# A change to a kernel

A Trainium2 kernel in raw Bass. Each change is traced through the code before it is run; then its result is given, and at the end why.

## The inputs

From the reference program:

~~~python
D_MODEL = 1024
BATCH = 1
SEQ = 512
DEPTH = 1
DEC_BATCH = 1
DEC_SEQ = 32
PAST_LEN = 128
CHUNK = 64
QBLOCK = 128
H_D = 4
DK_D = 64
DV_D = 128
H_R = 4
DK_R = 128
DV_R = 128
MIX_WIDTH = H_D * DV_D + H_R * DV_R
IN_COLS = 2 * H_D * 2 * DK_D + H_D * DV_D + 2 * H_R * DK_R + 2 * H_R * DV_R
N_MEM = 256
H_X = 4
HD_X = D_MODEL // H_X
PEER_HEADS = 8
N_KEYS = 128
N_EXPERTS = N_KEYS * N_KEYS
PEER_TOPK = 16
D_KEY = 256
PEER_BLOCK = 256
EPS = 1e-6
kernel_name = 'hybrid_diffattn_retnet_peer_stream_step'
_drawn_inputs = setup_inputs
def setup_inputs(seed: int = 0) -> dict:
    key = jax.random.key(seed)
    ks = jax.random.split(key, 32)
    nrm = lambda k, shape, s: jax.random.normal(k, shape, jnp.float32) * s
    gain = lambda k, shape: 1.0 + 0.01 * jax.random.normal(k, shape, jnp.float32)
    return {
        'x_prompt': nrm(ks[0], (BATCH, SEQ, D_MODEL), 1.0),
        'x_sample': nrm(ks[1], (DEC_BATCH, DEC_SEQ, D_MODEL), 1.0),
        'mem_prompt': nrm(ks[2], (BATCH, N_MEM, D_MODEL), 1.0),
        'cache_da_k': nrm(ks[3], (DEPTH, DEC_BATCH, PAST_LEN, H_D, 2, DK_D), 1.0),
        'cache_da_v': nrm(ks[4], (DEPTH, DEC_BATCH, PAST_LEN, H_D, DV_D), 1.0),
        'state_ret': nrm(ks[5], (DEPTH, DEC_BATCH, H_R, DK_R, DV_R), 1.0),
        'cache_mem_k': nrm(ks[6], (DEPTH, DEC_BATCH, N_MEM, H_X, HD_X), 1.0),
        'cache_mem_v': nrm(ks[7], (DEPTH, DEC_BATCH, N_MEM, H_X, HD_X), 1.0),
        'g_mix': gain(ks[8], (DEPTH, D_MODEL)),
        'w_in': nrm(ks[9], (DEPTH, D_MODEL, IN_COLS), D_MODEL ** -0.5),
        'lam_q1': nrm(ks[10], (DEPTH, DK_D), 0.1),
        'lam_k1': nrm(ks[11], (DEPTH, DK_D), 0.1),
        'lam_q2': nrm(ks[12], (DEPTH, DK_D), 0.1),
        'lam_k2': nrm(ks[13], (DEPTH, DK_D), 0.1),
        'g_da': gain(ks[14], (DEPTH, H_D, DV_D)),
        'g_ret': gain(ks[15], (DEPTH, H_R, DV_R)),
        'w_out': nrm(ks[16], (DEPTH, MIX_WIDTH, D_MODEL), MIX_WIDTH ** -0.5),
        'g_cross': gain(ks[17], (DEPTH, D_MODEL)),
        'g_mem': gain(ks[18], (DEPTH, D_MODEL)),
        'w_xq': nrm(ks[19], (DEPTH, D_MODEL, D_MODEL), D_MODEL ** -0.5),
        'w_xk': nrm(ks[20], (DEPTH, D_MODEL, D_MODEL), D_MODEL ** -0.5),
        'w_xv': nrm(ks[21], (DEPTH, D_MODEL, D_MODEL), D_MODEL ** -0.5),
        'w_xo': nrm(ks[22], (DEPTH, D_MODEL, D_MODEL), D_MODEL ** -0.5),
        'g_ffn': gain(ks[23], (DEPTH, D_MODEL)),
        'w_pq': nrm(ks[24], (DEPTH, D_MODEL, PEER_HEADS * D_KEY), D_MODEL ** -0.5),
        'peer_k1': nrm(ks[25], (DEPTH, PEER_HEADS, N_KEYS, D_KEY // 2), (D_KEY // 2) ** -0.5),
        'peer_k2': nrm(ks[26], (DEPTH, PEER_HEADS, N_KEYS, D_KEY // 2), (D_KEY // 2) ** -0.5),
        'peer_u': nrm(ks[27], (DEPTH, N_EXPERTS, D_MODEL), D_MODEL ** -0.5),
        'peer_v': nrm(ks[28], (DEPTH, N_EXPERTS, D_MODEL), PEER_HEADS ** -0.5),
        'g_final': gain(ks[29], (D_MODEL,)),
    }
def setup_inputs(seed=0):
    import zlib
    import numpy as np
    out = dict(_drawn_inputs(seed))
    spreads = {}
    factors = {'g_mix': 2.877,
     'lam_q1': 5.719,
     'g_da': 19.953,
     'g_ret': 5.601,
     'g_cross': 8.0,
     'g_mem': 5.785,
     'g_ffn': 29.264,
     'g_final': 34.167,
     'cache_da_k': 7.273,
     'cache_da_v': 8.0}
    for name, (base, spread) in spreads.items():
        noise = np.random.default_rng([zlib.crc32(name.encode()), seed]).standard_normal(out[name].shape)
        drawn = base * np.exp(spread * noise) if base else spread * noise
        out[name] = __import__('jax').numpy.asarray(drawn.astype(out[name].dtype))
    for name, factor in factors.items():
        out[name] = (out[name] * factor).astype(out[name].dtype)
    return out
~~~

## The kernel

This version passes the check below. Parts that the changes do not touch are left out, as marked.

~~~python
from contextlib import ExitStack
import numpy as np
import concourse.bass as bass
from concourse import mybir
ALU = mybir.AluOpType
ACT = mybir.ActivationFunctionType
AX_X = mybir.AxisListType.X
F32 = mybir.dt.float32
F32R = mybir.dt.float32r
BF16 = mybir.dt.bfloat16
U32 = mybir.dt.uint32
P = 128
D = 1024
C = D // P
TP, TS = 512, 32
T = TP + TS
HT = T // 2
TILES = [(0, 128), (128, 128), (256, 128), (384, 128), (512, 32)]
NT = len(TILES)
HEADS = 4
DK = 64
PAST = 128
CHUNK = 64
MEM = 256
# ... lines 25 to 32 left out
NPAR = 8
QD, KD, VD, QR, KR, VR, GR = range(7)
NB_IN = 7
MK, MV, XQ = 0, 2, 4
NB_X = 6
SLOTS = 7
# ... lines 39 to 41 left out
def block_number(i, b):
    return i * 7 + {QD: 0, KD: 1, VD: 2, KR: 3, QR: 4, VR: 5, GR: 6}[b]
# ... lines 44 to 48 left out
S_QR, S_MK0, S_KR, S_MK1, S_VR, S_GR, S_MV0 = range(7)
S_MV1, S_QD, S_KD, S_VD = range(4)
# ... lines 51 to 56 left out
NG = TS
# ... lines 58 to 79 left out
STEPS = P // KG
# ... lines 81 to 95 left out
        self.eng, self.sem, self.here = eng, sem, 0
# ... lines 97 to 99 left out
    def link(self, ins):
        ins.then_inc(self.sem, 1)
        self.here += 1
        self.eng.wait_ge(self.sem, self.here)
def encoder_step(nc, d):
    with ExitStack() as whole:
        def sem(name):
            return whole.enter_context(nc.semaphore(name))
        plan = Plan(nc, nc.sbuf_base)
        xT = plan.place("xT", [P, C, T])
        sq = plan.place("sq", [P, 2, T])
        sq_sum = plan.place("sq_sum", [P, T])
        rms = plan.place("rms", [P, T])
        ident = plan.place("ident", [P, P])
        ones = plan.place("ones", [P, P])
        eps = plan.place("eps", [P, 2])
        gains = plan.place("gains", [P, 5, C])
        par = plan.place("par", [P, HEADS, NPAR])
        iota = plan.place("iota", [P, P])
        table = plan.place("table", [P, 1])[:]
        lam_in = plan.place("lam_in", [P, 4, DK])
        lam = plan.place("lam", [P, 4])
        rcol = plan.place("rcol", [P, NT])
        wring = plan.place("wring", [P, SLOTS, C, P])
        bank = [whole.enter_context(nc.psum_tensor(f"bank{b}", [P, 512], F32)) for b in range(8)]
        x_landed = [sem(f"x_landed{p}") for p in range(4)]
        const_landed = sem("const_landed")
        w_landed = [sem(f"w_landed{s}") for s in range(SLOTS)]
        sq_ready, sq_used, rms_ready = sem("sq_ready"), sem("sq_used"), sem("rms_ready")
        sums_ready = sem("sums_ready")
        h_ready = sem("h_ready")
# ... lines 131 to 136 stand in the diff
        in_done, in_taken = sem("in_done"), sem("in_taken")
        cache_landed = sem("cache_landed")
        s_ready, s_taken, max_ready, e_ready = sem("s_ready"), sem("s_taken"), sem("max_ready"), sem("e_ready")
        a_ready, at_ready, at_taken, pv_ready, pv_taken = (
# ... lines 141 to 151 left out
        mem_landed = sem("mem_landed")
# ... lines 153 to 161 left out
        hi_ready, lo_ready = sem("hi_ready"), sem("lo_ready")
# ... lines 163 to 187 left out
        hs = [halves.place(n, [P, C, T], F32R) for n in ("h_hi", "h_lo")]
        us01 = [halves.place(n, [P, 2, C, P], F32R) for n in ("u_hi", "u_lo")]
        front = Plan(nc, halves.end)
        def fr(name, shape, dt=F32):
            return front.place(name, shape, dt)
        dist = fr("dist", [P, TP])
        dist_s = fr("dist_s", [P, PAST + TS])
# ... lines 195 to 197 left out
        memT = fr("memT", [P, C, MEM])
        memn = fr("memn", [P, C, MEM])
        hp = fr("hp", [P, NPAR])
        qdT, kdT, qrT, krT, grT = (fr(n, [P, T]) for n in ("qdT", "kdT", "qrT", "krT", "grT"))
        vd, vr, kn = (fr(n, [P, NT, P]) for n in ("vd", "vr", "kn"))
        ck, cv, st_in = fr("ck", [P, PAST]), fr("cv", [P, P]), fr("st_in", [P, P])
        S = fr("S", [P, 2, 2, TP])
# ... lines 205 to 207 left out
        sqo = fr("sqo", [P, T])
        rmo = fr("rmo", [P, T])
        qs = fr("qs", [P, T])
        im = fr("im", [P, TP + TS])
        st = fr("st", [P, NT, P])
        ro = fr("ro", [P, T])
        mkT, mv = fr("mkT", [P, 2, MEM]), fr("mv", [P, 2, MEM])
        cmk, cmv = fr("cmk", [P, 2, MEM]), fr("cmv", [P, 2, MEM])
        xqT = fr("xqT", [P, 2, T])
# ... lines 217 to 222 stand in the diff
        assert over_mem.end <= front.start_of["kdT"]
        over_values = Plan(nc, front.start_of["vd"])
        third = [over_values.place(n, [P, C, P], F32R) for n in ("third_hi", "third_lo")]
        assert over_values.end <= front.start_of["cv"]
        over_mixed = Plan(nc, front.start_of["mixedT"])
        first_vd = [over_mixed.place(n, [P, C, P], F32R) for n in ("vd_hi", "vd_lo")]
        assert over_mixed.end <= front.start_of["memT"]
# ... lines 230 to 313 left out
        assert over_h.end <= after_hs.start_of["acc"] + 4 * (NB - 1) * D
        block = whole.enter_context(nc.Block())
        def half(h):
# ... lines 317 to 323 stand in the diff
        H_FINAL = C
# ... lines 325 to 331 stand in the diff
        MIXED_BANK = {(0, 0): 0, (0, 1): 1, (1, 0): 2, (1, 1): 3}
        CROSS_BANK = {(0, 0): 0, (0, 1): 1, (1, 0): 7, (1, 1): 3}
        UNITS_AT = {0: (0, 3), ("turn", 0): (3, 3), ("values", 0): (3, 5), ("values", 1): (5, 8),
                    2: (8, 12), 3: (12, 16), ("turn", 4): (16, 18)}
        OUTPUT_DONE = {(0, 0): 1, (1, 0): 2, (0, 1): 3, (1, 1): 4}
        def made(i, u):
            return i * TURN + (U_FIRST + u + 1)
        def room(i, u):
            return i * TURN + (U_FIRST + u + 1)
        def in_sbuf(i, u):
            return i * TURN + (U_FIRST + u + 3)
# ... lines 343 to 356 left out
        def _(sp):
            for s in (*act_stored, kd_stored, mk_stored, mv_stored):
                sp.sem_inc(s, 16)
            for s in (vd_stored, st_stored):
                sp.sem_inc(s, 32)
            def load_x(q):
                sp.dma_start(xT[:, 2 * q:2 * q + 2], d["x"][:, 2 * q:2 * q + 2]).then_inc(x_landed[q], 16)
            def weights(slot, src):
                sp.dma_start(wring[:, slot], src).then_inc(w_landed[slot], 16)
            def turn_weights(h, b, slot):
                weights(slot, d["w_in"][h, b])
            sp.dma_start(gains[:], d["gains"]).then_inc(gains_landed, 16)
            load_x(0)
            turn_weights(0, QD, S_QD)
# ... lines 371 to 392 stand in the diff
            def store_differential(h, keys, values):
                after(scaled, keys)
                sp.dma_start(d["kd_out"][h], kdT[:]).then_inc(kd_stored, 16)
                after(in_taken, values)
# ... lines 397 to 403 stand in the diff
                sp.dma_start(d["mv_out"][i], mv[:]).then_inc(mv_stored, 16)
            def store_states(i):
                after(st_ready, i + 1)
                sp.dma_start(d["st_out"][i, 0], st[:, 3]).then_inc(st_stored, 16)
                sp.dma_start(d["st_out"][i, 1], st[:, 4]).then_inc(st_stored, 16)
            def split(n):
                after(lo_ready, n + 1)
            def clear(n):
                sp.dma_start(gate_zeros[n],
                             zeros[:][:, None, :].to_broadcast([P, ZROW // ZW, ZW])).then_inc(zero_landed, 16)
            split(block_number(0, QD))
# ... lines 415 to 422 stand in the diff
                split(block_number(i, KR))
                turn_weights(i + 1, KD, S_KD)
                clear(i * 12 + 0)
                split(block_number(i, QR))
                weights(S_MV1, d["w_x"][i, MV + 1])
                clear(i * 12 + 1)
                after(in_done, made(i, U_MK0))
                turn_weights(i + 1, QD, S_QD)
                clear(i * 12 + 2)
                split(block_number(i, VR))
                turn_weights(i + 1, VR, S_VR)
                clear(i * 12 + 3)
                split(block_number(i, GR))
                turn_weights(i + 1, GR, S_GR)
# ... lines 437 to 443 stand in the diff
                clear(i * 12 + 6)
                split(block_number(i + 1, KD))
                turn_weights(i + 1, KR, S_KR)
                clear(i * 12 + 7)
                after(in_done, made(i, U_MV))
                weights(S_MV0, d["w_x"][i + 1, MV])
# ... lines 450 to 455 stand in the diff
                weights(S_MK1, d["w_x"][i + 1, MK + 1])
                clear(i * 12 + 10)
                clear(i * 12 + 11)
                store_states(i)
                after(ro_ready, i + 1)
                head_cache(i + 1)
                store_differential(i + 1, scaled_of(i, S_OF_KD), in_sbuf(i, U_VDT + 1))
# ... lines 463 to 467 left out
            sp.wait_ge(in_done, made(last, U_MK0))
            weights(1, d["w_out"][0])
            sp.wait_ge(in_done, made(last, U_MK1))
            weights(3, d["w_out"][2])
            store_memory_keys(last)
            sp.wait_ge(in_done, made(last, U_MV + 1))
# ... lines 474 to 481 left out
            def memory_keys(h):
                sp.dma_start(mkT[:], d["mk_out"][h]).then_inc(mk_landed, 16)
            def cached_keys(h):
                sp.dma_start(cmk[:], d["cache_mem_k"][h]).then_inc(cmk_landed, 16)
            def memory_values(h):
                sp.dma_start(mv[:], d["mv_out"][h]).then_inc(mv_landed, 16)
# ... lines 488 to 574 left out
            def weighed_tile(g, j, table, nxt):
                made_low(g, j, False)
                sp.sem_inc(passed, 1)
# ... lines 578 to 596 left out
            def second_tiles(q, nxt):
                for j in range(GROUP):
                    sp.wait_ge(low_ready, q * GROUP + (KEYS + j + 1 - POOL_TILES))
                    sp.sem_inc(passed, 1)
# ... lines 601 to 614 left out
            def reload_group(used, g, p):
                sp.wait_ge(wf_ready, used * GROUP + GROUP)
                sp.sem_inc(passed, 1)
# ... lines 618 to 623 left out
            for c in range(0, C, 2):
                sp.wait_ge(h_ready, H_FINAL + c + 2)
# ... lines 626 to 629 left out
        def _(pool):
            def low(n, slot, dst, hi):
                pool.wait_ge(hi_ready, n + 1)
                pool.tensor_tensor(dst, wring[:, slot], hi.bitcast(F32), ALU.subtract).then_inc(lo_ready, 1)
            def low_block(n, raw, slot):
                low(n, raw, us[1][slot], us[0][slot])
            def low_mixed(first, chunks, to):
                for k, c in enumerate(chunks):
                    pool.wait_ge(mixed_high, first + k + 1)
                    pool.tensor_tensor(to[1][:, c], mixedT[:, c], to[0][:, c].bitcast(F32),
                                       ALU.subtract).then_inc(mixed_low, 1)
# ... lines 641 to 647 stand in the diff
                of_head(i, VR)
                of_head(i, GR)
                for b in (QD, KD, VD, KR, QR):
                    of_head(i + 1, b)
            of_head(HEADS - 1, VR)
            of_head(HEADS - 1, GR)
# ... lines 654 to 656 left out
            for b in range(C):
# ... lines 658 to 660 left out
                elif b == 2:
                    pool.wait_ge(first_high, 1)
                    c = MIXED_LAST[1]
                    pool.tensor_tensor(hs[1][:, c, half(0)], mixedT[:, c, half(0)],
                                       hs[0][:, c, half(0)].bitcast(F32), ALU.subtract).then_inc(first_low, 1)
# ... lines 666 to 724 left out
            for k in range(KG):
                to, src = slice(NG * k, NG * k + NG), slice(STEPS * k, STEPS * k + STEPS)
                pool.dma_start(eidx[to, P:NROWS], eu[0:NG, src]).then_inc(shuf_landed, 16)
                pool.dma_start(gk[to, P:NROWS], gk_of[0:NG, src]).then_inc(shuf_landed, 16)
                pool.dma_start(aidx[to, P:NROWS], au[0:NG, src]).then_inc(shuf_landed, 16)
# ... lines 730 to 744 left out
            for n, c in enumerate(SQ_POOLED):
                pool.wait_ge(sq_ready, C * NORM_FINAL + c + 1)
# ... lines 747 to 752 left out
        def _(pe):
            def norm_sums(k):
                pe.wait_ge(sq_used, C * (k + 1) + 2)
                if k:
                    pe.wait_ge(rms_ready, k)
                pe.matmul(bank[6][:, 0:HT], ones[:], sq_sum[:, 0:HT], start=True, stop=True)
# ... lines 759 to 767 stand in the diff
                pe.matmul(bank[7][:, 0:P], zeros[:, 0:P], zeros[:, 0:P], start=True, stop=True)
            def passes(out, whi, wlo, xhi, xlo, first, last):
                pe.matmul(out, whi, xhi, start=first, stop=False)
                pe.matmul(out, whi, xlo, start=False, stop=False)
                return pe.matmul(out, wlo, xhi, start=False, stop=last)
            def halves_ready(n):
                pe.wait_ge(hi_ready, n + 1)
                pe.wait_ge(lo_ready, n + 1)
# ... lines 776 to 787 left out
            def project(i, b, free, first=0):
                halves_ready(block_number(i, b))
                for h in range(2):
                    pe.wait_ge(in_taken, free + h)
                    for c in range(C):
                        m = product(bank[(first + h) % 2][:, 0:HT], HALF_SLOT[b], c, h, c == 0, c == C - 1)
                    m.then_inc(in_done, 1)
            def turn_values(values, free):
                pe.wait_ge(scaled, values)
                pe.wait_ge(in_taken, free)
# ... lines 798 to 801 left out
                m.then_inc(in_done, 2)
            def memory_keys(i, to, slot):
# ... lines 804 to 806 left out
                m.then_inc(in_done, 1)
            def memory_values(i, b, slot, turn):
                pe.wait_ge(w_landed[slot], turn)
                pe.wait_ge(in_taken, room(i, U_MV + b))
# ... lines 811 to 814 left out
                m.then_inc(in_done, 1)
            def scores(i, t):
                q0, rows = TILES[t]
                pe.wait_ge(s_taken, i * NT + t + 1)
                if t == 4:
                    pe.wait_ge(cache_landed, (i + 1) * 48)
                    pe.sem_inc(passed, 1)
# ... lines 822 to 832 left out
            def turn(i, t):
# ... lines 834 to 836 left out
                if t == 4:
                    pe.sem_inc(passed, 1)
# ... lines 839 to 862 left out
            def mixer_turn(i, last):
# ... lines 864 to 875 left out
                pe.wait_ge(in_taken, room(i, U_MK1))
# ... lines 877 to 891 left out
                pe.wait_ge(in_taken, room(i, U_KT + 1))
# ... lines 893 to 897 left out
                m.then_inc(in_done, 2)
# ... lines 899 to 905 left out
                pe.wait_ge(in_taken, in_sbuf(i, U_KT + 1))
# ... lines 907 to 942 left out
            def begin_chunk(n, c):
# ... lines 944 to 949 left out
                for h in range(2):
                    m = product(bank[2 * n + h][:, 0:HT], n, c, h, c == 0, c == C - 1)
                    if c == C - 1:
                        m.then_inc(in_done, 1)
            begin_chunk(0, 0)
            begin_chunk(0, 1)
            begin_chunk(1, 0)
            begin_chunk(1, 1)
# ... lines 958 to 976 stand in the diff
                    product(bank[to[b, h]][:, 0:HT], b, c, h, c == 0, False, of)
            def output_projection(n, taken, done, of):
                for b in range(2, C):
# ... lines 980 to 1026 left out
            def cross_head(i, last):
# ... lines 1028 to 1040 left out
                def xturn(t):
# ... lines 1042 to 1044 left out
                    if t == 4:
                        pe.sem_inc(passed, 1)
# ... lines 1047 to 1050 left out
                def xvalues(t):
# ... lines 1052 to 1056 left out
                    if t == 4:
                        pe.wait_ge(cmv_landed, i * 16 + 16)
                        pe.sem_inc(passed, 1)
# ... lines 1060 to 1105 left out
            def unit(n, j, h, slot):
                pe.wait_ge(unit_taken, n * 2 + (h + 1))
                out = bank[(2 * j + h + 2) % 4][:, 0:HT]
                for c in range(C):
                    m = product(out, slot, c, h, c == 0, c == C - 1)
                m.then_inc(unit_done, 1)
# ... lines 1112 to 1143 left out
            def first_products(g, j, pooled):
                pe.wait_ge(hi_ready, g * GROUP + (FRONT + NPQ + j + 1))
                if pooled:
                    pe.wait_ge(lo_ready, g * GROUP + (FRONT + NPQ + j + 1))
# ... lines 1148 to 1208 left out
            pe.wait_ge(sq_used, C * NORM_FINAL + 2 + C - len(SQ_POOLED))
            pe.wait_ge(rms_ready, NORM_FINAL)
            for t in range(TP // P):
                m = pe.matmul(bank[6][:, t:t + 1], sq_sum[:, t * P:(t + 1) * P], ones[:, 0:1], start=False, stop=t == TP // P - 1)
            m.then_inc(sums_ready, 1)
            pe.wait_ge(sf_ready, 1)
            pe.matmul(bank[1][:, 0:NG], ones[:], sf[:], start=True, stop=True).then_inc(sums_s_ready, 1)
# ... lines 1216 to 1220 left out
        def _(act):
            def squares(chunk, src, n, parity):
                act.wait_ge(sq_used, chunk + 1)
                act.activation(sq[:, parity, 0:n], src, ACT.Square).then_inc(sq_ready, 1)
            def roots(k):
                if k == NORM_FFN:
                    act.wait_ge(xq_ready, 2 * HEADS)
                elif k == NORM_CROSS:
                    act.wait_ge(scaled, scaled_of(HEADS - 1, S_OF_GR))
                act.wait_ge(sums_ready, k + 1)
# ... lines 1231 to 1240 stand in the diff
            LOADS = {QD: (32, 16), KD: (32, 16), VD: (32, 16), QR: (32, 16), KR: (32, 32),
                     VR: (16, 16), GR: (16, 16)}
            def high_of_head(i, b):
                per_head, first = LOADS[b]
                split_high(RAW_SLOT[b], i * per_head + first, HALF_SLOT[b])
            def high_mixed(c, to=hs):
                act.activation(to[0][:, c], mixedT[:, c], ACT.Copy).then_inc(mixed_high, 1)
            def out_high(slot, landed, b):
                act.wait_ge(w_landed[slot], landed)
                act.activation(out_halves(b)[0], wring[:, slot], ACT.Copy).then_inc(hi_ready, 1)
# ... lines 1251 to 1255 left out
            def output_highs(k, taken, done, blocks, to):
                for m in range(C):
# ... lines 1258 to 1262 left out
                    act.activation(to[0][:, m], xT[:, m], ACT.Copy, scale=gains[:, k, m:m + 1]).then_inc(xh_ready, 1)
                    squares(C * k + m, xT[:, m], T, m % 2)
            for s, n in ((in_taken, 2), (at_taken, 1), (ro_copied, 1), (drms_ready, 1), (xe_ready, 1),
                         (x_taken, 2), (xt_taken, 1),
                         (unit_taken, 4), (sc_taken, 1)):
                act.sem_inc(s, n)
            act.wait_ge(sq_used, 2)
            act.activation(table, table, ACT.Sqrt)
            def high_of_x(c):
                act.activation(hs[0][:, c], xT[:, c], ACT.Copy, scale=gains[:, NORM_MIX, c:c + 1]).then_inc(xh_ready, 1)
            def high_part(b, part, done):
                act.activation(us[0][HALF_SLOT[b]][:, part], wring[:, RAW_SLOT[b], part], ACT.Copy).then_inc(done, 1)
            act.wait_ge(gains_landed, 16)
            for q in range(C // 2):
                act.wait_ge(x_landed[q], 16)
                high_of_x(2 * q)
                high_of_x(2 * q + 1)
                if q == 0:
                    for b in (QD, KD):
# ... lines 1282 to 1293 stand in the diff
            def unit_T(n, dst, fn=ACT.Copy, scale=1.0, first=0):
                for h in range(2):
                    unit(n + h, dst[:, half(h)], bank[(first + h) % 2][:, 0:HT], fn, scale)
            def unit_rows(n, dst):
                unit(n, dst[:, 0:4].rearrange("p t n -> p (t n)"), bank[0][:])
                unit(n + 1, dst[0:TS, 4], bank[1][0:TS, 0:P])
            def mixer_turn(i, last):
# ... lines 1301 to 1336 left out
                unit_rows(made(i, U_VRT), vr)
                exps(3)
                act.wait_ge(mixed_ready, i * 2 + 2)
                unit_T(made(i, U_GR), grT)
                if not last:
                    high_of_head(i + 1, KD)
                else:
# ... lines 1344 to 1351 stand in the diff
                if last:
                    for c in MIXED_EARLY[:3]:
                        high_mixed(c)
# ... lines 1355 to 1359 left out
                act.wait_ge(in_done, made(i, U_KT + 1))
                act.wait_ge(par_ready, i + 1)
                act.activation(kn[:, 0:4].rearrange("p t n -> p (t n)"), bank[0][:], ACT.Copy,
                               scale=hp[:, TAIL:TAIL + 1])
                act.activation(kn[0:TS, 4], bank[1][0:TS, 0:P], ACT.Copy,
                               scale=hp[0:TS, TAIL_S:TAIL_S + 1]).then_inc(in_taken, 2)
# ... lines 1366 to 1369 left out
                act.activation(sqo[:], od[:], ACT.Square).then_inc(dsq_ready, 1)
# ... lines 1371 to 1376 left out
                act.activation(rmo[:, HT:T], bank[7][:, 0:HT], ACT.Sqrt, scale=1.0 / (P * sc2),
                               bias=eps[:, 1:2]).then_inc(drms_ready, 1)
                act.wait_ge(ro_ready, i + 1)
                act.activation(ro[:, 0:TP], bank[2][:], ACT.Copy)
                act.activation(ro[:, TP:T], bank[3][:, 0:TS], ACT.Copy).then_inc(ro_copied, 1)
# ... lines 1382 to 1388 left out
                act.activation(sqo[:], ro[:], ACT.Square).then_inc(dsq_ready, 1)
# ... lines 1390 to 1398 left out
                act.activation(rmo[:, HT:T], bank[7][:, 0:HT], ACT.Sqrt, scale=1.0 / P,
                               bias=eps[:, 0:1]).then_inc(drms_ready, 1)
                if not last:
                    act.wait_ge(vd_stored, i * 32 + 64)
                    unit_rows(made(i, U_VDT), vd)
                    act.activation(table, eps[:, 0:1], ACT.Exp)
                else:
                    for h in range(2):
# ... lines 1407 to 1425 stand in the diff
            with act.Fori(0, HEADS - 1) as i:
                mixer_turn(i, False)
            mixer_turn(HEADS - 1, True)
            output_highs(NORM_CROSS, wo_taken, wo_done, OUT_WO, h2)
            xq_next = (qrT, krT)
            def query_unit(turn, k, first=False):
# ... lines 1432 to 1434 left out
                act.activation(xq_next[b][:, half(h)], out[:, 0:HT], ACT.Copy).then_inc(x_taken, 1)
            def block_after(turn, b):
                split_high(XQ + b, turn * 16 + 16 * (HEADS + 2), b)
            def cross_head(i, last):
                def xexp(t):
                    rows = TILES[t][1]
                    act.wait_ge(xmax_ready, i * NT + (t + 1))
                    act.activation(E[0:rows, t % 2], bank[2 + t % 2][0:rows, 0:MEM], ACT.Exp,
                                   scale=(D // HEADS) ** -0.5, bias=xn[0:rows, t % 2:t % 2 + 1],
                                   accum_out=xr[0:rows, t % 2:t % 2 + 1]).then_inc(xe_ready, 1)
                def xturned(t):
                    rows = TILES[t][1]
                    act.wait_ge(xt_ready, i * NT + (t + 1))
                    act.activation(eT[:].rearrange("p (k n) -> p k n", k=2)[:, :, 0:rows],
                                   bank[4][:, 0:2 * P].rearrange("p (k n) -> p k n", k=2)[:, :, 0:rows],
                                   ACT.Copy).then_inc(xt_taken, 1)
# ... lines 1451 to 1491 left out
            def high(free, slot, landed, dst):
                act.wait_ge(w_landed[slot], landed)
                act.wait_ge(unit_done, free)
                act.activation(dst, wring[:, slot], ACT.Copy).then_inc(hi_ready, 1)
            def gate_exp(unit):
                act.wait_ge(dif_ready, unit + 1)
                mine = gexp[:, slice(*EXP_HEADS[unit])].rearrange("p h t k -> p (h t k)")
                act.activation(mine, mine, ACT.Exp).then_inc(gexp_ready, 1)
            def two_heads(i, first, last):
                for j in range(2):
                    for s in range(2):
# ... lines 1503 to 1513 left out
                        if first and b == 0:
                            roots(NORM_FFN)
                            for rows, t in ((slice(0, P), slice(0, NT - 1)), (slice(0, TS), slice(NT - 1, NT))):
                                a = act.activation(rcol[rows, t], bank[7][rows, HT + t.start:HT + t.stop], ACT.Sqrt,
                                                   scale=1.0 / D, bias=eps[rows, 0:1])
# ... lines 1519 to 1525 left out
                    for t in range(NT - 1):
                        for s in range(2):
                            act.activation(mine[:, s, t], bank[4 + s][:, t * P:(t + 1) * P], ACT.Copy,
                                           scale=rcol[:, t:t + 1])
# ... lines 1530 to 1562 left out
            def w_high(x, s, p):
                act.wait_ge(wf_ready, x + (1 - WEIGHED * GROUP))
                act.activation(w_hi[:, s, 0:ND], wf[:, p], ACT.Copy).then_inc(whi_ready, 1)
            def w_high_made(x):
# ... lines 1567 to 1572 left out
                act.activation(w_hi[:, j, 0:ND], src, ACT.Copy).then_inc(whi_ready, 1)
# ... lines 1574 to 1597 left out
            for c in range(C):
                act.wait_ge(y_taken, c + 1)
                if c < 2:
                    act.wait_ge(sq_used, C * NORM_FINAL + c + 1)
                elif c - 2 in SQ_POOLED:
                    act.wait_ge(sq_pooled, (c - 2) // 2 + 1)
                else:
                    act.wait_ge(sq_used, C * NORM_FINAL + 2 + (c - 1) // 2)
                act.activation(sq[:, c % 2, 0:TP], xT[:, c, 0:TP], ACT.Square).then_inc(sq_ready, 1)
            act.wait_ge(xs_added, 1)
            act.activation(sq_s[:], xT[:, :, TP:T], ACT.Square).then_inc(sqs_ready, 1)
            act.wait_ge(sums_ready, NORM_FINAL + 1)
            act.activation(rms4[:], bank[6][:, 0:TP // P], ACT.Sqrt, scale=1.0 / D, bias=eps[:, 0:1]).then_inc(rms_ready, 1)
            act.wait_ge(sums_s_ready, 1)
            act.activation(rms[:, TP:T], bank[1][:, 0:NG], ACT.Sqrt, scale=1.0 / D,
                           bias=eps[:, 0:1]).then_inc(rms_s_ready, 1)
        @block.vector
        def _(dve):
            step = Steps(dve, vec)
            def add_squares(chunk, n, parity, to=sq_sum):
                dve.wait_ge(sq_ready, chunk + 1)
                dve.tensor_tensor(to[:, 0:n], to[:, 0:n], sq[:, parity, 0:n], ALU.add).then_inc(sq_used, 1)
                dve.wait_ge(sq_used, chunk + 3)
            def no_squares():
                step.link(dve.memset(sq_sum[:], 0))
            def low_of_x(k, highs, c, to):
                dve.wait_ge(xh_ready, highs + c + 1)
                dve.scalar_tensor_tensor(out=to[1][:, c], in0=xT[:, c], scalar=gains[:, k, c:c + 1],
                                         in1=to[0][:, c].bitcast(F32), op0=ALU.mult,
                                         op1=ALU.subtract).then_inc(xl_ready, 1)
            def low_part(b, part, high, done):
                dve.wait_ge(*high)
                dve.tensor_tensor(us[1][HALF_SLOT[b]][:, part], wring[:, RAW_SLOT[b], part],
                                  us[0][HALF_SLOT[b]][:, part].bitcast(F32), ALU.subtract).then_inc(done, 1)
            def scale(tile, filled):
                dve.wait_ge(in_taken, filled)
                dve.tensor_tensor(tile[:], tile[:], rms[:], ALU.mult).then_inc(scaled, 1)
            def scale_values(filled):
                for h in range(2):
                    dve.wait_ge(in_taken, filled + h)
                    dve.tensor_tensor(vT[:, half(h)], vT[:, half(h)], rms[:, half(h)], ALU.mult).then_inc(scaled, 1)
            def low_last(c, high, to):
                dve.wait_ge(mixed_high, high)
                dve.tensor_tensor(to[1][:, c], mixedT[:, c], to[0][:, c].bitcast(F32),
                                  ALU.subtract).then_inc(last_low, 1)
            for s, n in ((s_taken, 1), (pv_taken, 2), (mixed_ready, 2), (wo_taken, 2), (xo_taken, 2),
                         (xpv_taken, 2)):
# ... lines 1645 to 1652 stand in the diff
            low_part(QD, slice(0, C // 2), (half_high, 1), half_low)
            low_part(QD, slice(C // 2, C), (hi_ready, 1), lo_ready)
            low_part(KD, slice(0, C // 2), (half_high, 2), half_low)
            low_of_x(NORM_MIX, HALVES_MIX, 2, hs)
# ... lines 1657 to 1678 stand in the diff
                a = dve.tensor_tensor_reduce(out=lam_in[:, 2 * m], in0=lam_in[:, 2 * m], in1=lam_in[:, 2 * m + 1],
                                             scale=1.0, scalar=0.0, op0=ALU.mult, op1=ALU.add,
                                             accum_out=lam[:, m:m + 1])
            a.then_inc(lam_ready, 1)
            dve.wait_ge(lam_ready, 2)
            step.link(dve.tensor_tensor(lam[:, 0:1], lam[:, 3:4], lam[:, 2:3], ALU.subtract))
            step.link(dve.tensor_scalar(lam[:, 0:1], lam[:, 0:1], -LAM_INIT, None, ALU.add))
            def mixer_turn(i, last):
                step.restart()
                step.link(dve.tensor_copy(hp[:], par[:, i]))
                dve.sem_inc(par_ready, 1)
# ... lines 1690 to 1714 left out
                def output(t):
                    rows = TILES[t][1]
                    dve.wait_ge(pv_ready, i * NT + (t + 1))
                    dve.tensor_copy(od[:, tile_cols(t)],
                                    bank[5 + t % 2][:, 0:rows]).then_inc(pv_taken, 1)
# ... lines 1720 to 1725 stand in the diff
                    combined(t)
                    if t == 1:
                        scale(qrT, in_sbuf(i, U_QR + 1))
                    elif t == 2:
                        scale(krT, in_sbuf(i, U_KR + 1))
                    elif t == 4:
                        scale(grT, in_sbuf(i, U_GR + 1))
# ... lines 1733 to 1766 left out
                if last:
# ... lines 1768 to 1778 left out
                    dve.tensor_tensor(hs[1][:, c, half(1)], mixedT[:, c, half(1)],
                                      hs[0][:, c, half(1)].bitcast(F32), ALU.subtract).then_inc(last_low, 1)
# ... lines 1781 to 1792 left out
            def residual(k, done, taken, highs, to, banks):
                for b in range(C):
                    for h in range(2):
# ... lines 1796 to 1798 left out
                        dve.tensor_tensor(x, out[:, 0:HT], x, ALU.add).then_inc(taken, 1)
# ... lines 1800 to 1802 left out
            def inverse_rms(k):
                dve.wait_ge(rms_ready, k + 1)
# ... lines 1805 to 1880 left out
            def low(n, s):
                dve.wait_ge(hi_ready, n + (FRONT + NPQ + 1))
                dve.tensor_tensor(us[1][s], wring[:, s], us[0][s].bitcast(F32), ALU.subtract).then_inc(low_ready, 1)
# ... lines 1884 to 1961 left out
            waiting, unit = None, 0
            for p in range(PH):
# ... lines 1964 to 1976 left out
                if p + 1 == EXP_HEADS[unit][1]:
                    assert waiting is None and lows <= GROUP * EXP_AFTER[unit] + 4
                    dve.sem_inc(dif_ready, 1)
                    waiting, unit = unit, unit + 1
# ... lines 1981 to 1992 left out
            for rows, t, of in SPARSE:
                to = gk_of[rows] if of else gk[:, 0:P]
# ... lines 1995 to 2083 left out
def kernel(**inputs):
# ... lines 2085 to 2094 left out
    w_x = np.stack([chunked(a[n][0]).reshape(HEADS, 2, P, C, P) for n in ("w_xk", "w_xv", "w_xq")], 1)
# ... lines 2096 to 2122 left out
    par = np.zeros((P, HEADS, NPAR))
# ... lines 2124 to 2128 left out
    par = par.astype(np.float32)
# ... lines 2130 to 2161 left out
    mv = o["mv_out"].transpose(2, 1, 0, 3).reshape(MEM, HEADS, 2 * P)
# ... lines 2163 to 2165 left out
~~~

## The check

Each version is built for the chip and then run in the instruction-level simulator with its race detector on. The run must end, and the outputs must be finite and agree with the reference within bounds. A version can fail by a data race, a semaphore race, a deadlock, NaN or inf, wrong values, a read of memory that it has not written, or a refusal by the build. The simulator fills memory that was never written with NaN and refuses most reads of bytes that still belong to an earlier tile.

## Change 1, to the kernel above

~~~diff
--- before.py
+++ after.py
@@ -131,6 +131,8 @@
         gains_landed, ones_landed = sem("gains_landed"), sem("ones_landed")
         half_high, half_low = sem("half_high"), sem("half_low")
         scaled = sem("scaled")
+        first_diag, first_spread, rms_spread, rm_ready, mk_scaled = (
+            sem("first_diag"), sem("first_spread"), sem("rms_spread"), sem("rm_ready"), sem("mk_scaled"))
         vec, passed = sem("vec_steps"), sem("waits_passed")
         lam_ready = sem("lam_ready")
         out_stored = sem("out_stored")
@@ -217,6 +219,8 @@
         E = fr("E", [P, 2, MEM])
         eT = fr("eT", [P, MEM])
         xm, xn, xr = (fr(n, [P, 2]) for n in ("xm", "xn", "xr"))
+        rmc = fr("rmc", [P, 2])
+        rm = memT[:, 0]
         vT = xqT[:, 0]
         over_mem = Plan(nc, front.start_of["memT"])
         h2 = [over_mem.place("h2_hi", [P, C, T], F32R)]
@@ -317,7 +321,7 @@
             return slice(h * HT, (h + 1) * HT)
         def tile_cols(t):
             return slice(TILES[t][0], TILES[t][0] + TILES[t][1])
-        CONSTS = [(ident, "ident"), (lam_in, "lam"), (par, "par"), (iota, "iota"), (dist, "dist"),
+        CONSTS = [(lam_in, "lam"), (par, "par"), (iota, "iota"), (dist, "dist"),
                   (decay, "decay"), (cross_scale, "cross_scale")]
         NCONST = 16 * (len(CONSTS) + 1)
         NORM_MIX, NORM_MEM, NORM_CROSS, NORM_FFN, NORM_FINAL = range(5)
@@ -325,7 +329,8 @@
         HALVES_MIX, HALVES_CROSS, HALVES_FFN, HALVES_FIRST = 0, C, 2 * C, 3 * C
         SCALED_FIRST, SCALED_TURN = 4, 9
         S_OF_QR, S_OF_KR, S_OF_VR, S_OF_GR, S_OF_QD, S_OF_KD, S_OF_VD = 1, 2, 4, 5, 6, 7, 9
-        WARM = 14
+        WARM = 30
+        TOKEN_SUMS, MEMORY_SUMS, MEMORY_SPREAD = 500, 506, 128
         MIXED_EARLY = [c for c in range(C) if c % HEADS < HEADS - 1]
         MIXED_LAST = [HEADS - 1, 2 * HEADS - 1]
         CROSS_EARLY, CROSS_LAST = list(range(2 * (HEADS - 1))), [2 * HEADS - 2, 2 * HEADS - 1]
@@ -371,22 +376,15 @@
             turn_weights(0, KD, S_KD)
             for q in range(1, 4):
                 load_x(q)
-            for tile, name in ((ones, "ones"), (eps, "eps")):
+            for tile, name in ((ones, "ones"), (eps, "eps"), (ident, "ident")):
                 sp.dma_start(tile[:], d[name]).then_inc(ones_landed, 16)
             turn_weights(0, VD, S_VD)
             sp.dma_start(memT[:], d["mem"]).then_inc(mem_landed, 16)
-            for tile, name in CONSTS:
-                sp.dma_start(tile[:], d[name]).then_inc(const_landed, 16)
-            sp.dma_start(dist_s[0:TS, :], d["dist_s"]).then_inc(const_landed, 16)
             turn_weights(0, QR, S_QR)
-            turn_weights(0, VR, S_VR)
-            turn_weights(0, GR, S_GR)
-            weights(S_MV0, d["w_x"][0, MV])
             def head_cache(h):
                 sp.dma_start(ck[:], d["cache_k"][h]).then_inc(cache_landed, 16)
                 sp.dma_start(cv[:], d["cache_v"][h]).then_inc(cache_landed, 16)
                 sp.dma_start(st_in[:], d["state"][h]).then_inc(cache_landed, 16)
-            head_cache(0)
             def after(s, n):
                 sp.wait_ge(s, n)
                 sp.sem_inc(passed, 1)
@@ -397,7 +395,7 @@
                 sp.dma_start(d["vd_out"][h], vd[:, 0:4]).then_inc(vd_stored, 16)
                 sp.dma_start(d["vds_out"][h], vd[0:TS, 4]).then_inc(vd_stored, 16)
             def store_memory_keys(i):
-                after(in_taken, in_sbuf(i, U_MK1))
+                after(mk_scaled, i + 1)
                 sp.dma_start(d["mk_out"][i], mkT[:]).then_inc(mk_stored, 16)
             def store_memory_values(i):
                 after(in_taken, in_sbuf(i, U_MV + 1))
@@ -415,8 +413,15 @@
             weights(S_MK0, d["w_x"][0, MK])
             split(block_number(0, KD))
             turn_weights(0, KR, S_KR)
+            for tile, name in CONSTS:
+                sp.dma_start(tile[:], d[name]).then_inc(const_landed, 16)
+            sp.dma_start(dist_s[0:TS, :], d["dist_s"]).then_inc(const_landed, 16)
+            turn_weights(0, VR, S_VR)
             split(block_number(0, VD))
             weights(S_MK1, d["w_x"][0, MK + 1])
+            turn_weights(0, GR, S_GR)
+            weights(S_MV0, d["w_x"][0, MV])
+            head_cache(0)
             store_differential(0, 2, 2 + 8)
             sp.wait_ge(zero_ready, 1)
             with sp.Fori(0, HEADS - 1) as i:
@@ -437,7 +442,6 @@
                 clear(i * 12 + 4)
                 after(in_done, made(i, U_MK1))
                 turn_weights(i + 1, VD, S_VD)
-                store_memory_keys(i)
                 clear(i * 12 + 5)
                 split(block_number(i + 1, QD))
                 weights(S_MK0, d["w_x"][i + 1, MK])
@@ -450,6 +454,7 @@
                 clear(i * 12 + 8)
                 after(in_done, made(i, U_MV + 1))
                 turn_weights(i + 1, QR, S_QR)
+                store_memory_keys(i)
                 store_memory_values(i)
                 clear(i * 12 + 9)
                 split(block_number(i + 1, VD))
@@ -641,7 +646,7 @@
             def of_head(i, b):
                 low_block(block_number(i, b), RAW_SLOT[b], HALF_SLOT[b])
             pool.memset(zeros[:], 0).then_inc(zero_ready, 1)
-            low(block_number(0, VD), S_VD, first_vd[1][:], first_vd[0][:])
+            pool.wait_ge(lo_ready, 3)
             of_head(0, KR)
             of_head(0, QR)
             with pool.Fori(0, HEADS - 1) as i:
@@ -759,9 +764,33 @@
                 m = pe.matmul(bank[7][:, 0:HT], ones[:], sq_sum[:, HT:T], start=True, stop=True)
                 if k != NORM_FFN:
                     m.then_inc(sums_ready, 1)
+            def token_sums():
+                pe.wait_ge(ones_landed, 48)
+                pe.wait_ge(sq_used, C * (NORM_MIX + 1) + 2)
+                for t in range(NT):
+                    rows = TILES[t][1]
+                    m = pe.matmul(bank[7][0:rows, TOKEN_SUMS + t:TOKEN_SUMS + t + 1], sq_sum[:, tile_cols(t)],
+                                  ones[:, 0:1], start=True, stop=True)
+                m.then_inc(sums_ready, 1)
+            def spread_tokens():
+                pe.wait_ge(first_diag, NT)
+                for t in range(NT):
+                    rows = TILES[t][1]
+                    out = bank[6][:, t * P:(t + 1) * P] if t < 4 else bank[7][:, 0:rows]
+                    m = pe.matmul(out, ones[0:rows, :], kn[0:rows, t, 0:rows], start=True, stop=True)
+                m.then_inc(first_spread, 1)
             def memory_sums():
                 pe.wait_ge(sq_used, C * (NORM_MEM + 1) + 2)
-                pe.matmul(bank[5][:, 0:MEM], ones[:], sqo[:, 0:MEM], start=True, stop=True).then_inc(sums_ready, 1)
+                for t in range(2):
+                    m = pe.matmul(bank[7][:, MEMORY_SUMS + t:MEMORY_SUMS + t + 1], sqo[:, t * P:(t + 1) * P],
+                                  ones[:, 0:1], start=True, stop=True)
+                m.then_inc(sums_ready, 1)
+            def spread_memory():
+                pe.wait_ge(first_diag, NT + 2)
+                for t in range(2):
+                    m = pe.matmul(bank[7][:, MEMORY_SPREAD + t * P:MEMORY_SPREAD + (t + 1) * P], ones[:], vr[:, t],
+                                  start=True, stop=True)
+                m.then_inc(first_spread, 1)
             pe.sem_inc(unit_done, 4)
             pe.wait_ge(zero_ready, 1)
             for _ in range(WARM):
@@ -958,19 +987,19 @@
             for c in range(2, C):
                 begin_chunk(0, c)
                 begin_chunk(1, c)
-            pe.wait_ge(ones_landed, 32)
-            norm_sums(NORM_MIX)
             halves_ready(block_number(0, VD))
             for h in range(2):
-                pe.wait_ge(in_taken, 3 + h)
                 for c in range(C):
-                    m = passes(bank[h][:, 0:HT], first_vd[0][:, c], first_vd[1][:, c], hs[0][:, c, half(h)],
+                    m = passes(bank[4 + h][:, 0:HT], first_vd[0][:, c], first_vd[1][:, c], hs[0][:, c, half(h)],
                                hs[1][:, c, half(h)], c == 0, c == C - 1)
+                    if h == 0 and c == 2:
+                        token_sums()
                 m.then_inc(in_done, 1)
                 if h == 0:
-                    memory_sums()
-            pe.wait_ge(const_landed, NCONST)
+                    spread_tokens()
+            memory_sums()
             turn_values(SCALED_FIRST, 8)
+            spread_memory()
             def begin_output(n, b, h, chunks, of, to):
                 halves_ready(n + b)
                 for c in chunks:
@@ -1231,10 +1260,20 @@
                 for h in range(2):
                     a = act.activation(rms[:, half(h)], bank[6 + h][:, 0:HT], ACT.Sqrt, scale=1.0 / D, bias=eps[:, 0:1])
                 a.then_inc(rms_ready, 1)
+            def token_roots():
+                act.wait_ge(ones_landed, 48)
+                act.wait_ge(sums_ready, NORM_MIX + 1)
+                for rows, t in ((slice(0, P), slice(0, NT - 1)), (slice(0, TS), slice(NT - 1, NT))):
+                    a = act.activation(rcol[rows, t], bank[7][rows, TOKEN_SUMS + t.start:TOKEN_SUMS + t.stop], ACT.Sqrt,
+                                       scale=1.0 / D, bias=eps[rows, 0:1])
+                a.then_inc(rms_ready, 1)
             def memory_roots():
                 act.wait_ge(sums_ready, NORM_MEM + 1)
-                act.activation(rmo[:, 0:MEM], bank[5][:, 0:MEM], ACT.Sqrt, scale=1.0 / D,
+                act.activation(rmc[:], bank[7][:, MEMORY_SUMS:MEMORY_SUMS + 2], ACT.Sqrt, scale=1.0 / D,
                                bias=eps[:, 0:1]).then_inc(rms_ready, 1)
+            def memory_gain(c):
+                act.activation(memn[:, c], memT[:, c], ACT.Copy,
+                               scale=gains[:, NORM_MEM, c:c + 1]).then_inc(h_ready, 1)
             def split_high(slot, landed, dst_slot):
                 act.wait_ge(w_landed[slot], landed)
                 act.activation(us[0][dst_slot], wring[:, slot], ACT.Copy).then_inc(hi_ready, 1)
@@ -1282,12 +1321,15 @@
                         act.wait_ge(w_landed[RAW_SLOT[b]], 16)
                         high_part(b, slice(0, C // 2), half_high)
                         high_part(b, slice(C // 2, C), hi_ready)
-            for c in range(C):
-                squares(C * NORM_MIX + c, xT[:, c], T, c % 2)
             act.wait_ge(w_landed[S_VD], 16)
             act.activation(first_vd[0][:], wring[:, S_VD], ACT.Copy).then_inc(hi_ready, 1)
-            act.wait_ge(mem_landed, 16)
-            act.wait_ge(ones_landed, 32)
+            act.activation(sq_sum[:], xT[:, 0], ACT.Square).then_inc(sq_ready, 1)
+            for c in range(1, C):
+                squares(C * NORM_MIX + c, xT[:, c], T, c % 2)
+                if c == C // 2:
+                    act.wait_ge(mem_landed, 16)
+                if c >= C // 2:
+                    memory_gain(c - C // 2)
             def unit(n, dst, src, fn=ACT.Copy, scale=1.0):
                 act.wait_ge(in_done, n)
                 act.activation(dst, src, fn, scale=scale).then_inc(in_taken, 1)
@@ -1344,8 +1386,11 @@
                     split_high(2, 16 * (2 * HEADS + 1), 1)
                 exps(4)
                 def memory_values(b):
-                    unit(made(i, U_MV + b), mv[:, :, b * P:(b + 1) * P],
-                         bank[b][:, 0:MEM].rearrange("p (m n) -> p m n", m=2))
+                    act.wait_ge(in_done, made(i, U_MV + b))
+                    for m in range(2):
+                        a = act.activation(mv[:, m, b * P:(b + 1) * P], bank[b][:, m * P:(m + 1) * P], ACT.Copy,
+                                           scale=rmc[:, m:m + 1])
+                    a.then_inc(in_taken, 1)
                 act.wait_ge(mv_stored, i * 16 + 16)
                 memory_values(0)
                 turned(3)
@@ -1407,19 +1452,25 @@
                         act.wait_ge(mixed_ready, 2 + 2 * HEADS + h)
                         act.activation(hs[0][:, MIXED_LAST[1], half(h)], mixedT[:, MIXED_LAST[1], half(h)],
                                        ACT.Copy).then_inc(mixed_high if h else first_high, 1)
-            for c in range(C // 2):
-                squares(C * NORM_MEM + c, memT[:, c], MEM, c % 2)
             unit_T(1, qdT)
-            roots(NORM_MIX)
-            for c in range(C // 2, C):
-                squares(C * NORM_MEM + c, memT[:, c], MEM, c % 2)
             for h in range(2):
                 unit(3 + h, kdT[:, half(h)], bank[2 + h][:, 0:HT])
+            token_roots()
+            act.activation(sqo[:, 0:MEM], memT[:, 0], ACT.Square).then_inc(sq_ready, 1)
+            for c in range(1, C):
+                squares(C * NORM_MEM + c, memT[:, c], MEM, c % 2)
+            act.wait_ge(first_spread, 1)
+            act.activation(rms[:, 0:TP], bank[6][:], ACT.Copy)
+            act.activation(rms[:, TP:T], bank[7][:, 0:TS], ACT.Copy).then_inc(rms_spread, 1)
+            unit(5, vT[:, half(0)], bank[4][:, 0:HT])
             high_of_head(0, KR)
-            unit(5, vT[:, half(0)], bank[0][:, 0:HT])
+            unit(6, vT[:, half(1)], bank[5][:, 0:HT])
             memory_roots()
-            unit(6, vT[:, half(1)], bank[1][:, 0:HT])
+            for c in range(C - C // 2, C):
+                memory_gain(c)
             high_of_head(0, QR)
+            act.wait_ge(first_spread, 2)
+            act.activation(rm, bank[7][:, MEMORY_SPREAD:MEMORY_SPREAD + MEM], ACT.Copy).then_inc(rm_ready, 1)
             unit_rows(7, vd)
             act.wait_ge(lam_ready, 1)
             act.activation(lam[:, 2:4], lam[:, 0:2], ACT.Exp).then_inc(lam_ready, 1)
@@ -1645,8 +1696,6 @@
                 dve.sem_inc(s, n)
             step.link(dve.memset(table, 1.0))
             dve.sem_inc(sq_used, 2)
-            no_squares()
-            step.link(dve.memset(sqo[:, 0:MEM], 0))
             dve.wait_ge(gains_landed, 16)
             low_of_x(NORM_MIX, HALVES_MIX, 0, hs)
             low_of_x(NORM_MIX, HALVES_MIX, 1, hs)
@@ -1657,22 +1706,33 @@
             low_part(KD, slice(C // 2, C), (hi_ready, 2), lo_ready)
             for c in range(3, C):
                 low_of_x(NORM_MIX, HALVES_MIX, c, hs)
-            for c in range(C):
-                add_squares(C * NORM_MIX + c, T, c % 2)
-            for c in range(C // 2):
-                add_squares(C * NORM_MEM + c, MEM, c % 2, to=sqo)
+            dve.wait_ge(hi_ready, 3)
+            dve.tensor_tensor(first_vd[1][:], wring[:, S_VD], first_vd[0][:].bitcast(F32),
+                              ALU.subtract).then_inc(lo_ready, 1)
+            def sum_squares(k, n, to):
+                dve.wait_ge(sq_ready, C * k + 1)
+                dve.sem_inc(sq_used, 1)
+                for c in range(1, C):
+                    add_squares(C * k + c, n, c % 2, to=to)
+            def diagonal(tile, rows, factor):
+                dve.tensor_scalar(tile, ident[0:rows, 0:rows], factor, None, ALU.mult).then_inc(first_diag, 1)
+            sum_squares(NORM_MIX, T, sq_sum)
+            dve.wait_ge(ones_landed, 48)
             dve.wait_ge(rms_ready, NORM_MIX + 1)
-            step.link(dve.reciprocal(rms[:], rms[:]))
+            step.link(dve.reciprocal(rcol[:, 0:NT - 1], rcol[:, 0:NT - 1]))
+            step.link(dve.reciprocal(rcol[0:TS, NT - 1:NT], rcol[0:TS, NT - 1:NT]))
+            for t in range(NT):
+                rows = TILES[t][1]
+                diagonal(kn[0:rows, t, 0:rows], rows, rcol[0:rows, t:t + 1])
+            sum_squares(NORM_MEM, MEM, sqo)
+            dve.wait_ge(rms_spread, 1)
             scale(qdT, 2 + 2)
-            for c in range(C // 2, C):
-                add_squares(C * NORM_MEM + c, MEM, c % 2, to=sqo)
             scale(kdT, 2 + 4)
+            scale_values(2 + 5)
             dve.wait_ge(rms_ready, NORM_MEM + 1)
-            step.link(dve.reciprocal(rmo[:, 0:MEM], rmo[:, 0:MEM]))
-            scale_values(2 + 5)
-            for c in range(C):
-                dve.scalar_tensor_tensor(out=memn[:, c], in0=memT[:, c], scalar=gains[:, NORM_MEM, c:c + 1],
-                                         in1=rmo[:, 0:MEM], op0=ALU.mult, op1=ALU.mult).then_inc(h_ready, 1)
+            step.link(dve.reciprocal(rmc[:], rmc[:]))
+            for t in range(2):
+                diagonal(vr[:, t], P, rmc[:, t:t + 1])
             no_squares()
             dve.wait_ge(const_landed, NCONST)
             for m in range(2):
@@ -1720,6 +1780,10 @@
                 for t in range(NT):
                     if t == 3:
                         scale_values(in_sbuf(i, U_VR))
+                        dve.wait_ge(in_taken, in_sbuf(i, U_MK1))
+                        dve.wait_ge(rm_ready, 1)
+                        dve.tensor_tensor(mkT[:], mkT[:], rm[:, None, :].to_broadcast([P, 2, MEM]),
+                                          ALU.mult).then_inc(mk_scaled, 1)
                     biased(t)
                     if t >= 2:
                         output(t - 2)
~~~

### Trace

1. The diff, hunk by hunk.
 - Five new semaphores: `first_diag`, `first_spread`, `rms_spread`, `rm_ready`, `mk_scaled`.
 - New tile `rmc` [P,2]; `rm` names `memT[:, 0]`.
 - `ident` moves from `CONSTS` to the `ones_landed` group.
 - `WARM` 14 to 30; column constants 500, 506, 128.
 - SP loads are reordered; `store_memory_keys` waits on `mk_scaled` and stands later in the loop.
 - Pool's low half of VD goes to DVE; Pool waits `lo_ready` 3.
 - PE: `token_sums`, `spread_tokens`, `memory_sums`, `spread_memory` on banks 6 and 7; VD products move from banks 0/1 to 4/5; two waits go.
 - ACT: column roots, `memory_gain`, first squares written straight into `sq_sum` and `sqo`, copies into `rms` and `rm`; `mv` is scaled by `rmc`.
 - DVE: memsets go; `sum_squares`, diagonals into `kn` and `vr`, in-place scaling of `mkT`.

2. Constants. `CONSTS` now has six entries, so `NCONST` = 16*(6+1) = 112, and seven DMAs add 112. `ones_landed` gets three DMAs, 48. PE waits 48 in `token_sums`, DVE before its reciprocals, ACT in `token_roots`, so `eps`, `ones` and `ident` land before their reads there. PE's removed `const_landed` wait covered `ident` for the transposes; 48 covers it now.

3. Low halves and slots. `block_number(0, VD)` is 2. DVE raises `lo_ready` to 1, 2, 3 for QD, KD, VD; the third follows `hi_ready` 3. Pool's wait for 3 makes its KR increment the fourth. S_MK1 equals S_VD (3), and its reload follows `split(block_number(0, VD))`, hence DVE's read. S_KR equals S_KD (2) and is reloaded after `lo_ready` 2. Closed.

4. Does `sq_used` still count? It starts at 2. ACT writes `sq_sum` from chunk 0 and `sq_ready` is 1; DVE waits 1 and adds 1, giving 3. Chunk 1 waits for 2 before writing `sq[:, 1]`; DVE's add gives 4 = chunk+3. Chunk 4 waits 5, reached once chunk 2 is added. Chunk 7 gives 10, which `token_sums` awaits. For memory, `sq_ready` 9 gives 11, chunk 9 waits 10, chunk 15 gives 18, which `memory_sums` awaits. The sequencer increment sits between waits of the same engine. No memset is needed, because the first square overwrites.

5. First scaling. `sq_sum` columns times ones give [rows,1] sums at columns 500 to 504 of bank 7; ACT roots them into `rcol`, and DVE takes reciprocals with linked waits. The diagonals are [rows, rows], last 32 by 32. `ones[0:rows, :]` transposed times a diagonal gives [128, rows], so bank 6 takes 4*128 columns and bank 7 takes 0:32. ACT copies both into `rms` and raises `rms_spread`. DVE waits on it before `scale(qdT, 4)`, `scale(kdT, 6)` and the values at 7 and 8. `in_taken` runs 2, 4, 6, 7, 8, and `turn_values(4, 8)` matches, also covering the removed bank 0/1 waits.

6. Memory scaling. `memory_gain` covers chunks 0 to 3 and then 4 to 7, so `h_ready` ends at 8 = `H_FINAL`. Is `memT[:, 0]` overwritten while still needed? ACT read it for gain and square before; `rm` is copied after `first_spread` 2, which depends on those squares through `sums_ready`. `over_mem` also covers it, but h2 is filled after the mixer's last turn. `rmc` is inverted by a linked step before the diagonals, and ACT's `mv` scaling follows `first_spread` 2.

7. `mkT`. DVE waits `in_sbuf(i, U_MK1)` after `in_sbuf(i, U_VR)`. The U_ definitions are left out; the slot order QR, MK0, KR, MK1, VR places MK1 earlier, so no new blockage shows. SP reaches `store_memory_keys(i)` after `made(i, U_MV + 1)`, and nothing printed makes that turn's products depend on the store. The shapes [P,2,MEM] against a broadcast [P,2,MEM] agree. Deadlock is not found.

8. Bank 7 users in order: warm matmuls, token sums 500:505, spread 0:32, memory sums 506:508, memory spread 128:384. Is each ACT read finished before the next PE write to the bank?
 - Token sums read, then spread: PE waits `first_diag` 5, which follows `rms_ready` from the token roots. Ordered.
 - Memory sums read, then memory spread: `first_diag` 7 follows `rms_ready` 2. Ordered.
 - Spread read, then memory sums: ACT runs `act.activation(rms[:, TP:T], bank[7][:, 0:TS], ACT.Copy)` after `first_spread` 1. PE, after `spread_tokens`, runs the 24 VD passes of h = 1 into bank 5 without any wait, then `memory_sums`, whose only wait is `sq_used` 18.

9. Does `sq_used` 18 imply that copy is done? Its last increment is DVE's add of chunk 15, needing `sq_ready` 16 from ACT. ACT issues all eight memory squares before `act.wait_ge(first_spread, 1)`. DVE waits `rms_spread` only after `sum_squares(NORM_MEM, MEM, sqo)`. So 18 can arrive while ACT is still waiting or copying bank 6, and no edge leads from the bank 7 copy to PE's write of columns 506 and 507.

10. The addresses are disjoint: columns 0:32 against 506:508, all 128 partitions. The Trainium skill's PSUM page says a TensorE write and a ScalarE read in one bank and quadrant collide even at disjoint columns, and that guarding goes by bank and quadrant, not address. Step 9 is therefore an unordered bank conflict. By time, 24 passes of 272 columns probably let the copy finish first, so a checker that looks at addresses or actual overlap could stay silent.

11. Remaining places. ACT's `rm` read of bank 7 precedes `unit_rows(7, vd)` on ACT, and later PE work waits on higher `in_taken`. Bank 6's copy precedes unit 5, inside `in_taken` 8. `kn` and `vr` are rewritten by ACT only after `first_spread` 2, so PE has read the diagonals.

12. Weighing. Values, counts and initial writes close. The one open place is bank 7 between ACT's copy into `rms[:, TP:T]` and PE's `memory_sums`. It is unordered on every schedule, although overlap is only possible. The forecast is a race report on the PSUM bank, with real doubt about whether disjoint columns are flagged.

Verdict before the run: it fails with a data race (chance of passing: 46 in 100).

### Result

The version failed with a data race.

~~~text
PsumBankConflict: PSUM bank conflict (core 0): PE WRITE(bank7) and the earlier Activation READ(bank7) both use PSUM bank 7, partitions 0-31, and nothing orders them: the earlier instruction is Activation instruction #42 and engine PE is only synchronized with Activation instructions through #40.
Prior Instruction I-8149 : ACT Activation out=[dt.float32@rms_52_set+512:[[544, 128], [1, 32]]] in=[dt.float32@bank7_set:[[512, 128], [1, 32]], 0, 1, 0] func=ActivationFunctionType.Copy  update:S[rms_spread]++1
Current Instruction I-4049 :  PE Matmult wait:S[sq_used]>=18 out=[dt.float32@bank7_set+506:[[512, 128], [1, 1]]] in=[dt.float32@ones_54_set:[[128, 128], [1, 1]], dt.float32@sqo_94_set:[[544, 128], [1, 128]]] start_tensor_calc=True stop_tensor_calc=True tile_size=(128, 128) tile_position=(0, 0) 
~~~

## Trying a fix

Steps 8 and 9 found it: the message's Activation #42 is the copy into `rms[:, TP:T]`. PE's wait `sq_used` 18 reaches only #40, the last memory square. `memory_sums` must also wait for `rms_spread` 1, which that copy raises.

~~~diff
--- before.py
+++ after.py
@@ -782,4 +782,5 @@
             def memory_sums():
                 pe.wait_ge(sq_used, C * (NORM_MEM + 1) + 2)
+                pe.wait_ge(rms_spread, 1)
                 for t in range(2):
                     m = pe.matmul(bank[7][:, MEMORY_SUMS + t:MEMORY_SUMS + t + 1], sqo[:, t * P:(t + 1) * P],
~~~

`rms_spread` rises when ACT has finished its read of bank 7, so both memory sums follow it. The wait closes no cycle: ACT's copies need `first_spread` 1, which PE raised before the h = 1 products, and the memory squares need only DVE. The semaphore is raised once, so no later increment disturbs the count. The other printed turns of bank 7 are ordered. What remains is a later fault in left-out mixer lines, such as reuse of `mkT` or `rm`. Chance of passing: 77 in 100.

The patched version failed with a data race.

~~~text
PsumBankConflict: PSUM bank conflict (core 0): Activation READ(bank7) and the earlier PE WRITE(bank7) both use PSUM bank 7, partitions 0-31, and nothing orders them: the earlier instruction is PE instruction #203 and engine Activation is only synchronized with PE instructions through #193. Two engines may not access one 2048-byte PSUM bank within the same 32-partition quadrant at the same time, reads included and whether or not their bytes overlap (here partitions 0-127 on PE and 0-127 on Activation): the bank is one single-ported RAM per partition and the hardware does not arbitrate. On trn2 the NEFF runs to completion and NRT reports TRAINIUM_NC_ERROR_TYPE_PSUM_COLLISION (NRT_EXEC_COMPLETED_WITH_ERR, code 1004), a colliding read can return corrupted data and a colliding Activation or DVE write is mostly dropped; measured for every pairing of a PE write, an Activation read or write and a DVE read or write in one block, clean across quadrants and across banks. Order the two with a semaphore wait, or put them on different banks. (neuron-cc's scheduler fences such pairs, in a pass conc
~~~

### A second try, on top of the first

The first fault is gone; another that it hid now shows. The message, cut at its end, sets an Activation read of bank 7, ordered only after PE #193, against PE's earlier write #203. Counting 30 warm matmuls, 96 passes, 24 + 5 + 5 + 24, two memory sums, likely five transposes and two spreads gives 193, the matmul that raises `first_spread` to 2. So the read is ACT's copy into `rm`. Write #203, ten instructions on, is likely in left-out lines of the first `mixer_turn`. ACT still has `high_of_head(0, QR)` before the copy, and PE's last printed wait, `in_taken` 8, stops at unit 6. Step 11 relied on later `in_taken` waits, which this write precedes. PE needs `rm_ready` 1; waiting at the end of `spread_memory` covers every later write.

~~~diff
--- before.py
+++ after.py
@@ -793,4 +793,5 @@
                                   start=True, stop=True)
                 m.then_inc(first_spread, 1)
+                pe.wait_ge(rm_ready, 1)
             pe.sem_inc(unit_done, 4)
             pe.wait_ge(zero_ready, 1)
~~~

The copy into `rm` raises `rm_ready` when its read of bank 7 is complete, and PE enters the mixer only after that. No cycle is seen: before the copy ACT needs `first_spread` 2, already raised, landed weights and units that PE has already produced. DVE's wait for the same value stays valid, since the semaphore rises once. The remaining doubt is a third fault deeper in the mixer, around the in-place scaling of `mkT` or the later life of `memT[:, 0]`. Chance of passing: 75 in 100.

The patched version passed the check.

The pass confirms that both missing orders are cured; the patched version was not run on a chip. The second wait gives up overlap of the first mixer's PE work on other banks with ACT's split and copy. "must also wait" and "PE needs" are too strong, for another bank would also serve. "PE's last printed wait, `in_taken` 8" is false: `pe.wait_ge(first_diag, NT + 2)` follows, though still before that copy. The place of write #203 is inferred from the count: its line is left out, and so are the columns that it writes.

## Why change 1 failed

The rule, from the Trainium skill's PSUM page, goes by bank and quadrant: disjoint columns do not help. It holds whichever of the two comes first, and so for both faults. In the first message the read came before the write. In the second the write had already come before the read that was meant to precede it, so if the two share columns, that read would take wrong values even without overlap in time. Before the change the memory sums used `bank[5]`, nothing was spread through `bank[7]`, and ACT's last early read there, in `roots(NORM_MIX)`, preceded the kdT units that `turn_values` awaits.

On a chip real overlap would raise an error and could corrupt the reads.

The trace in hindsight. The forecast was right, and steps 8 to 10 decided it. The first run settles step 10's doubt: the checker reports disjoint columns on missing order alone. That step's "probably let the copy finish first" is a timing guess that no run measured.

The trace missed the second fault. Step 8 stopped its list of bank 7 users at the memory spread. Step 11 let `rm`'s read rest on "later PE work waits on higher `in_taken`", which the second run refuted for one write. Step 12's "The one open place" is false for the same reason. Step 7 rests on the left-out U_ definitions. The patched version keeps the other counts and first writes, and it passed.

To carry over. When a change packs several small results into one PSUM bank, check each TensorE write against every access of another engine to that bank, by bank and quadrant and not by column, and ask what orders the two. For an earlier read, ask whether the awaited semaphore count is raised after that read or before it. Follow the last new read as far as the next code that writes the bank.
